# A change to a kernel

A Trainium2 kernel in Tile. Each change is traced through the code before it is run; then its result is given, and at the end why.

## The inputs

From the reference program:

~~~python
D_MODEL = 2048
BATCH = 1
SEQ = 512
DEPTH = 1
CHUNK = 64
Q_BLOCK = 2 * CHUNK
MIX_WIDTH = D_MODEL
ATTN_WIDTH = MIX_WIDTH // 2
ATTN_HEADS = 8
ATTN_HEAD_DIM = ATTN_WIDTH // ATTN_HEADS
LRU_WIDTH = MIX_WIDTH - ATTN_WIDTH
LRU_BLOCKS = 8
LRU_BLOCK_DIM = LRU_WIDTH // LRU_BLOCKS
CONV_WIDTH = 4
LRU_C = 8.0
OFF_Q = 0
OFF_K = OFF_Q + ATTN_WIDTH
OFF_V = OFF_K + ATTN_WIDTH
OFF_F = OFF_V + ATTN_WIDTH
OFF_LX = OFF_F + ATTN_HEADS
OFF_LY = OFF_LX + LRU_WIDTH
IN_COLS = OFF_LY + LRU_WIDTH
PEER_HEADS = 8
PEER_N_KEYS = 128
PEER_N_EXPERTS = PEER_N_KEYS * PEER_N_KEYS
PEER_QUERY_DIM = 256
PEER_HALF = PEER_QUERY_DIM // 2
PEER_TOPK = 16
PEER_TOKEN_BLOCK = 128
N_ADA = 6
EPS = 1e-6
kernel_name = 'hymba_fox_rglru_peer_adaln'
_drawn_inputs = setup_inputs
def setup_inputs(seed: int = 0) -> dict:
    key = jax.random.key(seed)
    ks = jax.random.split(key, 26)
    f32 = jnp.float32
    L, D = DEPTH, D_MODEL
    def nrm(k, shape, scale):
        return jax.random.normal(k, shape, f32) * scale
    a0 = jax.random.uniform(ks[12], (L, LRU_WIDTH), f32, 0.9, 0.999) ** (1.0 / LRU_C)
    return {
        'x': nrm(ks[0], (BATCH, SEQ, D), 1.0),
        'c': nrm(ks[1], (BATCH, D), 1.0),
        'w_ada': nrm(ks[2], (L, D, N_ADA * D), 0.5 * D ** -0.5),
        'b_ada': nrm(ks[3], (L, N_ADA * D), 0.01),
        'g_mix': 1.0 + nrm(ks[4], (L, D), 0.05),
        'w_in': nrm(ks[5], (L, D, IN_COLS), D ** -0.5),
        'b_f': jax.random.uniform(ks[6], (L, ATTN_HEADS), f32, 1.0, 4.0),
        'conv_w': nrm(ks[7], (L, CONV_WIDTH, LRU_WIDTH), CONV_WIDTH ** -0.5),
        'conv_b': nrm(ks[8], (L, LRU_WIDTH), 0.01),
        'lru_w_a': nrm(ks[9], (L, LRU_BLOCKS, LRU_BLOCK_DIM, LRU_BLOCK_DIM), LRU_BLOCK_DIM ** -0.5),
        'lru_b_a': nrm(ks[10], (L, LRU_WIDTH), 0.01),
        'lru_w_x': nrm(ks[11], (L, LRU_BLOCKS, LRU_BLOCK_DIM, LRU_BLOCK_DIM), LRU_BLOCK_DIM ** -0.5),
        'lru_b_x': nrm(ks[13], (L, LRU_WIDTH), 0.01),
        'lru_lambda': jnp.log(a0) - jnp.log1p(-a0),
        'g_attn_out': 1.0 + nrm(ks[14], (L, ATTN_WIDTH), 0.05),
        'g_lru_out': 1.0 + nrm(ks[15], (L, LRU_WIDTH), 0.05),
        'w_out': nrm(ks[16], (L, MIX_WIDTH, D), MIX_WIDTH ** -0.5),
        'g_ffn': 1.0 + nrm(ks[17], (L, D), 0.05),
        'peer_w_q': nrm(ks[18], (L, D, PEER_HEADS * PEER_QUERY_DIM), D ** -0.5),
        'peer_k1': nrm(ks[19], (L, PEER_HEADS, PEER_N_KEYS, PEER_HALF), PEER_HALF ** -0.5),
        'peer_k2': nrm(ks[20], (L, PEER_HEADS, PEER_N_KEYS, PEER_HALF), PEER_HALF ** -0.5),
        'peer_u': nrm(ks[21], (L, PEER_N_EXPERTS, D), D ** -0.5),
        'peer_v': nrm(ks[22], (L, PEER_N_EXPERTS, D), 1.0),
        'g_final': 1.0 + nrm(ks[23], (D,), 0.05),
    }
def setup_inputs(seed=0):
    import zlib
    import numpy as np
    out = dict(_drawn_inputs(seed))
    spreads = {}
    factors = {'conv_b': 3.893,
     'lru_b_a': 39.652,
     'lru_b_x': 8.0,
     'g_attn_out': 2.847,
     'g_lru_out': 2.672}
    for name, (base, spread) in spreads.items():
        noise = np.random.default_rng([zlib.crc32(name.encode()), seed]).standard_normal(out[name].shape)
        drawn = base * np.exp(spread * noise) if base else spread * noise
        out[name] = __import__('jax').numpy.asarray(drawn.astype(out[name].dtype))
    for name, factor in factors.items():
        out[name] = (out[name] * factor).astype(out[name].dtype)
    return out
~~~

## The kernel

This version passes the check below. Parts that the changes do not touch are left out, as marked.

~~~python
import math
from contextlib import ExitStack
import concourse.bass as bass
import concourse.tile as tile
from concourse import mybir
from concourse._compat import with_exitstack
F32 = mybir.dt.float32
F32R = mybir.dt.float32r
BF = mybir.dt.bfloat16
I32 = mybir.dt.int32
U32 = mybir.dt.uint32
AF = mybir.ActivationFunctionType
OP = mybir.AluOpType
AX = mybir.AxisListType
PSUM = bass.MemoryType.PSUM
DRAM = bass.MemoryType.DRAM
S, D, H = 512, 2048, 8
NT = S // 128
KC = D // 128
EPS = 1e-6
# ... lines 21 to 32 stand in the diff
NCOL = 0
for _n, _w in COLS:
    COFF[_n] = NCOL
    NCOL += _w
W_ORDER = [8, 0, 9, 1, 10, 2, 16, 17, 18]
for _h in range(3, 8):
    W_ORDER += [8 + _h, _h, 16 + _h]
W_LRU = [24]
for _b in range(1, 8):
    W_LRU += [24 + _b, 32 + _b - 1]
W_LRU.append(39)
# ... lines 44 to 47 left out
def program(ctx: ExitStack, tc: tile.TileContext, a):
    nc = tc.nc
    V, A, PE, G = nc.vector, nc.scalar, nc.tensor, nc.gpsimd
    def pool(stack, name, bufs=1, **kw):
        return stack.enter_context(tc.tile_pool(name=name, bufs=bufs, reuse_waits="tile", **kw))
    const = pool(ctx, "const")
    raw = pool(ctx, "raw", 4)
    hl = pool(ctx, "hl", 3)
    dram = ctx.enter_context(tc.tile_pool(name="dram", bufs=1, space=DRAM))
    cols = const.tile([128, NCOL], F32, name="cols")
# ... lines 58 to 60 left out
    jp = const.tile([128, 128], I32, name="jp")
    G.iota(jp, pattern=[[1, 128]], base=0, channel_multiplier=-1)
    ident = const.tile([128, 128], F32, name="ident")
    V.tensor_scalar(ident, jp, 0.0, None, op0=OP.is_equal)
    identb = const.tile([128, 128], BF, name="identb")
    V.tensor_scalar(identb, jp, 0.0, None, op0=OP.is_equal)
    maskb = const.tile([128, 128], BF, name="maskb")
    V.tensor_scalar(maskb, jp, 0.0, -1e30, op0=OP.is_gt, op1=OP.mult)
    iota = const.tile([128, 128], F32, name="iota")
    G.iota(iota, pattern=[[1, 128]], base=0, channel_multiplier=0, allow_small_or_imprecise_dtypes=True)
    eps = const.tile([128, 1], F32, name="eps")
    V.memset(eps, EPS)
    ones = const.tile([128, 128], F32, name="ones")
    V.memset(ones, 1.0)
    def hilo(hi, lo, src):
        A.copy(hi, src)
        V.tensor_tensor(out=lo, in0=src, in1=hi, op=OP.subtract)
    def stream(src, n=1024):
        r = raw.tile([128, 1024], F32, name="raw")
        nc.sync.dma_start(r[:, :n], src)
        hi = hl.tile([128, 1024], F32R, name="shi")
        lo = hl.tile([128, 1024], F32R, name="slo")
        hilo(hi[:, :n], lo[:, :n], r[:, :n])
        return hi, lo
    def three(ah, al, bh, bl):
        return ((ah, bh), (ah, bl), (al, bh))
    def rstd(pool, ss, n, scale):
        v = pool.tile([128, 16], F32, name="rs", tag="rs", bufs=4)[:, :n]
        A.activation(v, ss, AF.Sqrt, bias=eps, scale=scale)
        V.reciprocal(v, v)
        return v
    mod = const.tile([128, 6, 16], F32, name="mod")
# ... lines 93 to 103 stand in the diff
        return ([hp.tile([128, S], F32R, name="hh", tag=f"hh{k}") for k in range(KC)],
                [hp.tile([128, S], F32R, name="hlo", tag=f"hl{k}") for k in range(KC)])
    mix = ExitStack()
    silp = pool(mix, "silp")
    sil = silp.tile([128, D], F32, name="sil")
    nc.scalar.dma_start(sil, bass.AP(tensor=a["c"].tensor, offset=a["c"].offset, ap=[[0, 128], [1, D]]))
    A.activation(sil, sil, AF.Silu)
    araw, pro_pool = [None], [None]
    def ada(s, k):
        for half in range(2):
            r = araw[0].tile([128, 1024], F32, name="araw", bufs=7 if araw[0] is pro_pool[0] else None)
            n0 = (s * 16 + k) * 128
            nc.sync.dma_start(r, a["w_ada"][n0:n0 + 128, half * 1024:half * 1024 + 1024])
            V.scalar_tensor_tensor(out=r, in0=r, scalar=1.0, in1=sil[:, half * 1024:half * 1024 + 1024],
                                   op0=OP.mult, op1=OP.mult, accum_out=acc[:, s, k, half:half + 1])
        V.scalar_tensor_tensor(out=mod[:, s, k:k + 1], in0=acc[:, s, k, 0:1], scalar=acc[:, s, k, 1:2],
                               in1=b_ada[:, s, k:k + 1], op0=OP.add, op1=OP.add)
        if s in (1, 4):
            g = col("g_mix" if s == 1 else "g_ffn", k)
            V.scalar_tensor_tensor(out=gsc[s - 1][:, k:k + 1], in0=mod[:, s, k:k + 1], scalar=1.0, in1=g,
                                   op0=OP.add, op1=OP.mult)
    late_ada = [(s, k) for s in (2, 4, 3, 5) for k in range(16)]
    def some_ada(n):
        for _ in range(n):
# ... lines 128 to 130 left out
    def bank():
        return ps.tile([128, 512], F32, name="ps", tag="ps")
    def pbank():
        return ps.tile([128, 512], F32, name="pj", tag="pj", bufs=2)
    hh, hlo = htile()
    pacc = {}
    wfr = const.tile([128, 128], F32, name="wfr")
    nc.scalar.dma_start(wfr, a["w_f"])
    wfh = const.tile([128, 128], F32R, name="wfh")
    wfl = const.tile([128, 128], F32R, name="wfl")
    hilo(wfh, wfl, wfr)
    bf_row = const.tile([128, 8], F32, name="bf")
    nc.scalar.dma_start(bf_row, bass.AP(tensor=a["b_f"].tensor, offset=a["b_f"].offset, ap=[[0, 128], [1, 8]]))
    with tc.tile_pool(name="pro", bufs=1, reuse_waits="tile") as pro:
        araw[0] = pro_pool[0] = pro
        xT = pro.tile([128, KC, S], F32, name="xT")
        for t in range(NT):
            ts = slice(t * 128, t * 128 + 128)
            xt = pro.tile([128, D], F32, name="xt", bufs=2)
            for half in range(2):
                nc.scalar.dma_start(xt[:, half * 1024:half * 1024 + 1024], a["x"][ts, half * 1024:half * 1024 + 1024])
            junk = pro.tile([128, D], BF, name="junk")
            ss = pro.tile([128, 1], F32, name="ss", bufs=4)
            A.activation(junk, xt, AF.Square, accum_out=ss)
            r = rstd(pro, ss, 1, 1.0 / D)
            A.activation(xt, xt, AF.Copy, scale=r)
            for k4 in range(4):
                p = pbank()
# ... lines 159 to 185 left out
    def whilo(src):
        hi, lo = wt(F32R), wt(F32R)
# ... lines 188 to 191 left out
        V.tensor_scalar(mx, y, 0.0, None, op0=OP.max)
        e = wt()[:p, :n]
        V.scalar_tensor_tensor(out=e, in0=mx, scalar=-2.0, in1=y, op0=OP.mult, op1=OP.add)
        A.activation(e, e, AF.Exp)
        d = wt()[:p, :n]
        V.tensor_scalar(d, e, 2.0, None, op0=OP.add)
        V.reciprocal(d, d)
        V.tensor_tensor(out=e, in0=e, in1=d, op=OP.mult)
        V.tensor_tensor(out=d, in0=e, in1=e, op=OP.mult)
# ... lines 201 to 204 left out
        V.scalar_tensor_tensor(out=q, in0=q, scalar=1.0, in1=e, op0=OP.add, op1=OP.mult)
        V.scalar_tensor_tensor(out=q, in0=q, scalar=2.0, in1=mx, op0=OP.mult, op1=OP.add)
# ... lines 207 to 217 left out
    V.scalar_tensor_tensor(out=ny.rearrange("p (t h) -> p t h", t=NT), in0=p[:, :32].rearrange("p (t h) -> p t h", t=NT),
                           scalar=-1.0, in1=bf_row[:, None, :].to_broadcast([128, NT, 8]), op0=OP.mult, op1=OP.subtract)
    sp = log1p_exp(ny, 128, 32)
    V.tensor_scalar(sp, sp, math.sqrt(128.0), None, op0=OP.mult)
# ... lines 222 to 240 left out
        for half in range(2):
# ... lines 242 to 248 left out
    scale = 128 ** -0.5
# ... lines 250 to 272 left out
    def softmax(h, kq):
        (kh, kl), (qh, ql) = kq
        P = []
# ... lines 276 to 279 left out
        for i in (3, 2, 1, 0):
            L = (i + 1) * 128
            sl = slice(i * 128, L)
            pb, off = banks[i]
# ... lines 284 to 298 left out
    def attend(h, P, vT):
# ... lines 300 to 302 left out
        vh, vl = whilo(p)
        po = bank()
        pieces = []
        for grp in ((0,), (1, 3), (2,)):
            pt = bank()
            off = 0
# ... lines 309 to 327 left out
    for h in range(H):
# ... lines 329 to 331 left out
        P = softmax(h, kq)
        prev = (h, P, head_v(h))
    def lru_a(b):
        gr = wk.tile([128, 256], F32, name="gr", tag="gr", bufs=1)
# ... lines 336 to 349 left out
    def lru_gate(b, xc, xhl, gw):
        gp = []
        for g in range(2):
            p = bank()
            for n, (l, r) in enumerate(three(gw[:, g * 128:g * 128 + 128], gw[:, 256 + g * 128:384 + g * 128], *xhl)):
                PE.matmul(p, l, r, start=(n == 0), stop=(n == 2))
            gp.append(p)
        r_, i_ = wt(), wt()
        A.activation(r_, gp[0], AF.Sigmoid, bias=col("lru_b_a", b))
        A.activation(i_, gp[1], AF.Sigmoid, bias=col("lru_b_x", b))
        V.tensor_tensor(out=i_, in0=i_, in1=xc, op=OP.mult)
        th = wt()
        A.activation(th, r_, AF.Tanh, scale=lp[:, 0, b:b + 1])
        A.activation(r_, r_, AF.Exp, scale=lp[:, 1, b:b + 1])
        a2 = wt()
        A.activation(a2, r_, AF.Square)
        V.scalar_tensor_tensor(out=th, in0=a2, scalar=1.0, in1=th, op0=OP.add, op1=OP.mult)
        A.activation(th, th, AF.Sqrt)
        V.tensor_tensor(out=th, in0=th, in1=i_, op=OP.mult)
        hs = mp.tile([128, S], F32, name="hs", tag="m")
        V.tensor_tensor_scan(hs, r_, th, 0.0, op0=OP.mult, op1=OP.add)
        return hs
    def lru_out(b, hs, ly):
        ge = wt()
        A.activation(ge, ly, AF.Gelu_apprx_tanh)
        mg[8 + b] = hs
        V.tensor_tensor(out=hs, in0=hs, in1=ge, op=OP.mult)
        square_sum(1, mg[8 + b])
    def normalize(g, nm):
        p = bank()
        for t in range(NT):
            PE.matmul(p[:, t:t + 1], sq[g][:, t * 128:t * 128 + 128], ones[:, :1], start=True, stop=True)
        r = rstd(wk, p[:, :NT], NT, 1.0 / 1024)
        p = bank()
        for t in range(NT):
            PE.transpose(p[:, t * 128:t * 128 + 128], r[:, t:t + 1].to_broadcast([128, 128]), ident)
        rb = wt()
        A.copy(rb, p)
        for b in range(8):
            k = g * 8 + b
            V.scalar_tensor_tensor(out=mg[k], in0=mg[k], scalar=col(nm, b), in1=rb, op0=OP.mult, op1=OP.mult)
# ... lines 391 to 398 left out
            attend(*prev)
            prev = None
        hs[b] = lru_gate(b, *x)
        if b > 0:
            lru_y(b - 1)
        if b == 4:
            normalize(0, "g_attn_out")
    lru_y(7)
    mh, ml = htile()
    for k in range(8):
        hilo(mh[k], ml[k], mg[k])
# ... lines 410 to 422 stand in the diff
    x1 = {}
    ssq = const.tile([128, NT, 4], F32, name="ssq")
    for q in range(4):
        po = [bank(), bank(), bank(), pbank()]
        for k2 in range(KC // 2):
            wh, wl = stream(a["w_out"][q, k2])
            for j in range(2):
                k = k2 * 2 + j
                sl = slice(j * 512, j * 512 + 512)
                for t in range(NT):
                    ts = slice(t * 128, t * 128 + 128)
                    for i, (l, r) in enumerate(((mh[k], wh), (mh[k], wl), (ml[k], wh))):
                        PE.matmul(po[t], l[:, ts], r[:, sl], start=(k == 0 and i == 0), stop=(k == KC - 1 and i == 2))
            if q < 3:
                some_ada(1)
        for t in range(NT):
            xr = wt()
            nc.sync.dma_start(xr, a["x"][t * 128:t * 128 + 128, q * 512:q * 512 + 512])
            m = mp.tile([128, 512], F32, name="x1", tag="m")
            x1[t, q] = m
            V.tensor_tensor(out=m, in0=po[t], in1=ga1[q], op=OP.mult)
            V.tensor_tensor(out=m, in0=m, in1=xr, op=OP.add)
            nc.sync.dma_start(xspill[t, q], m)
            A.activation(xr, m, AF.Square, accum_out=ssq[:, t, q:q + 1])
    s4 = const.tile([128, NT], F32, name="s4")
    V.tensor_reduce(s4, ssq, axis=AX.X, op=OP.add)
    r4 = rstd(const, s4, NT, 1.0 / D)
    work.close()
    wh2, wl2 = htile()
    with tc.tile_pool(name="wk2", bufs=12, reuse_waits="tile") as wk2:
        for q in range(4):
            xs = []
            for t in range(NT):
                w = wk2.tile([128, 512], F32, name="w2", tag="w2")
# ... lines 457 to 462 stand in the diff
                for t in range(NT):
                    PE.transpose(p[:, t * 128:t * 128 + 128], xs[t][:, k4 * 128:k4 * 128 + 128], ident)
                f = wk2.tile([128, 512], F32, name="w2", tag="w2")
                A.activation(f, p, AF.Identity, bias=mod[:, 3, k:k + 1], scale=gsc[3][:, k:k + 1])
# ... lines 467 to 480 stand in the diff
        s2 = pool.tile([128, n], F32, name=nm, bufs=2)
        V.match_replace(s2, vals[:, 0:8], src, -3e38)
        V.max(vals[:, 8:16], s2)
        V.max_index(idx[:, 8:16], vals[:, 8:16], s2)
    def topk_tiles(pool, n):
        return (pool.tile([128, 2, H, 16], F32, name="v12", bufs=n), pool.tile([128, 2, H, 16], U32, name="i12", bufs=n),
                pool.tile([128, H, 16], F32, name="vs", bufs=n), pool.tile([128, H, 16], U32, name="ic", bufs=n))
    def topk(pool, tt, h, s1, s2):
        v12, i12, vs, ic = tt
        top16(pool, v12[:, 0, h], i12[:, 0, h], s1, 128, "mr")
        top16(pool, v12[:, 1, h], i12[:, 1, h], s2, 128, "mr")
        cd = pool.tile([128, 16, 16], F32, name="cd", bufs=2)
        V.tensor_tensor(out=cd, in0=v12[:, 0, h, :, None].to_broadcast([128, 16, 16]),
                        in1=v12[:, 1, h, None, :].to_broadcast([128, 16, 16]), op=OP.add)
        top16(pool, vs[:, h], ic[:, h], cd.rearrange("p a b -> p (a b)"), 256, "mr2")
    io16 = iota[:, None, :16]
    def decode(pool, tt):
        v12, i12, vs, ic = tt
        ab = pool.tile([128, 2, H * 16], U32, name="ab")
        icf = ic.rearrange("p h k -> p (h k)")
        V.tensor_scalar(ab[:, 0], icf, 4, None, op0=OP.logical_shift_right)
        V.tensor_scalar(ab[:, 1], icf, 15, None, op0=OP.bitwise_and)
        abf = pool.tile([128, 2, H * 16], F32, name="abf")
        V.tensor_copy(abf, ab)
        idf = pool.tile([128, 2, H, 16], F32, name="idf")
        V.tensor_copy(idf, i12)
        se = pool.tile([128, 2, H, 16], F32, name="se")
        for half in range(2):
            eq = pool.tile([128, H * 16, 16], F32, name="eq")
            V.tensor_tensor(out=eq, in0=abf[:, half, :, None].to_broadcast([128, H * 16, 16]),
                            in1=io16.to_broadcast([128, H * 16, 16]), op=OP.is_equal)
            eq4 = eq.rearrange("p (h k) m -> p h k m", h=H)
            V.tensor_tensor(out=eq4, in0=eq4, in1=idf[:, half, :, None, :].to_broadcast([128, H, 16, 16]), op=OP.mult)
            V.tensor_reduce(se[:, half], eq4, axis=AX.X, op=OP.add)
        wv = pool.tile([128, H, 16], F32, name="wv")
        V.tensor_tensor(out=wv, in0=vs, in1=vs[:, :, 0:1].to_broadcast([128, H, 16]), op=OP.subtract)
        A.activation(wv, wv, AF.Exp)
        sm = pool.tile([128, H], F32, name="sm")
        V.tensor_reduce(sm, wv, axis=AX.X, op=OP.add)
        V.reciprocal(sm, sm)
        V.tensor_tensor(out=wv, in0=wv, in1=sm[:, :, None].to_broadcast([128, H, 16]), op=OP.mult)
# ... lines 522 to 528 stand in the diff
        kh = tp.tile([128, 256], F32R, name="kh", bufs=2)
        kl = tp.tile([128, 256], F32R, name="kl", bufs=2)
        hilo(kh, kl, kr)
        sc = []
        for half in range(2):
            p = pbank()
            for hv in range(2):
                wh, wl = stream(a["w_q"][h * 2 + half, hv])
                for k8 in range(8):
                    k = hv * 8 + k8
                    for i, (l, r) in enumerate(three(wh, wl, wh2[k], wl2[k])):
                        PE.matmul(p, l[:, k8 * 128:k8 * 128 + 128], r, start=(k == 0 and i == 0),
                                  stop=(k == KC - 1 and i == 2))
            qh = tp.tile([128, S], F32R, name="qh", bufs=2)
            ql = tp.tile([128, S], F32R, name="ql", bufs=2)
            hilo(qh, ql, p)
            p = bank()
            c0 = half * 128
            for t in range(NT):
                ts = slice(t * 128, t * 128 + 128)
                for i, (l, r) in enumerate(three(qh, ql, kh, kl)):
# ... lines 550 to 796 stand in the diff
        return np.asarray(v).reshape(-1, 128).T
    c = np.ascontiguousarray
    w_in = np.asarray(i["w_in"])[0]
    blocks = np.concatenate([w_in[:, :3072], w_in[:, 3080:]], axis=1).reshape(2, 8, 128, 40, 128)
    blocks = blocks[:, :, :, W_ORDER, :]
    pro = blocks[:, :, :, :PRO, :].reshape(16, 128, PRO * 128)
    rest = blocks[:, :, :, PRO:, :].transpose(3, 0, 2, 1, 4).reshape(40 - PRO, 2, 128, 1024)
    w_f = w_in[:, 3072:3080].reshape(16, 128, 8).transpose(1, 0, 2).reshape(128, 128)
    k12 = np.concatenate([np.asarray(i["peer_k1"])[0][:, None], np.asarray(i["peer_k2"])[0][:, None]], axis=1)
    k12 = k12.transpose(0, 3, 1, 2).reshape(8, 128, 256)
    wg = np.concatenate([np.asarray(i["lru_w_a"])[0][:, None], np.asarray(i["lru_w_x"])[0][:, None]], axis=1)
    wg = wg.transpose(0, 2, 1, 3).reshape(8, 128, 256)
    return {
        "cols": c(np.concatenate([colm(np.asarray(i[n])[0]) for n, _ in COLS], axis=1)),
        "x": c(np.asarray(i["x"])[0]),
        "c": c(np.asarray(i["c"])),
        "w_ada": c(np.asarray(i["w_ada"])[0].T),
        "w_pro": c(pro),
        "w_in": c(rest),
        "w_f": c(w_f),
        "b_f": c(np.asarray(i["b_f"]).reshape(8, 1)),
        "w_gate": c(wg),
        "w_out": c(np.asarray(i["w_out"])[0].reshape(8, 2, 128, 4, 512).transpose(3, 0, 2, 1, 4).reshape(4, 8, 128, 1024)),
# ... lines 820 to 826 stand in the diff
    }
def kernel(**inputs):
    import numpy as np
    import concourse.bacc as bacc
    from concourse.bass_utils import run_bass_kernel_spmd
    arrays = layouts(inputs, np)
    nc = bacc.Bacc("TRN2", target_bir_lowering=False, num_devices=1)
    aps = {n: nc.dram_tensor(n, v.shape, mybir.dt.from_np(v.dtype), kind="ExternalInput").ap() for n, v in arrays.items()}
    aps["out"] = nc.dram_tensor("out", (1, S, D), F32, kind="ExternalOutput").ap()
    with tile.TileContext(nc, schedule_with_timeline_sim=True) as tc:
# ... lines 837 to 839 left out
~~~

## The check

Each version is built for the chip and then run in the instruction-level simulator with its race detector on. The run must end, and the outputs must be finite and agree with the reference within bounds. A version can fail by a data race, a semaphore race, a deadlock, NaN or inf, wrong values, a read of memory that it has not written, or a refusal by the build. The simulator fills memory that was never written with NaN and refuses most reads of bytes that still belong to an earlier tile. Tile gives a tile its slot at its first write; tiles of one tag take their slots in the order in which the code first writes them, while other ready work may be reordered; a deadlock over slots is found when the kernel is built.

## Change 1, to the kernel above

~~~diff
--- before.py
+++ after.py
@@ -21,12 +21,18 @@
 NB = 128
 C = 8
 PRO = 6
-ND = 3
-NDT = ND * 128
-NPRE = 46
+NX = 0
+NG = 128 + NX
+NDT = S - NG
+DT = [(0, 128 - NX), (128 - NX, 128), (256 - NX, 128)]
+NPRE = 60
 GBUF = 12
 GEB = 4
 GB = 3
+GBD = 2
+AHEAD_C = 0.2
+PUMP_D = 80
+PUMP_E = 0.95
 COLS = [("b_ada", 96), ("g_mix", 16), ("g_ffn", 16), ("g_attn_out", 8), ("g_lru_out", 8),
         ("conv_w", 32), ("conv_b", 8), ("lru_b_a", 8), ("lru_b_x", 8), ("lru_lambda", 8)]
 COFF = {}
@@ -93,11 +99,12 @@
     b_ada = cols[:, COFF["b_ada"]:COFF["b_ada"] + 96].rearrange("p (s k) -> p s k", s=6)
     gsc = {0: const.tile([128, 16], F32, name="gs1"), 3: const.tile([128, 16], F32, name="gs2")}
     acc = const.tile([128, 6, 16, 2], F32, name="acc")
-    wstage = dram.tile([ND, NB, 128, 128], F32, name="wd")
+    wst0 = dram.tile([NB, 128, 128 - NX], F32, name="wst0")
+    wst1 = dram.tile([2, NB, 128, 128], F32, name="wst1")
+    hspill2 = dram.tile([max(NX, 1), D], F32, name="hspill2")
     xspill = dram.tile([NT, 4, 128, 512], F32, name="xspill")
     gspill = dram.tile([NPRE, 128, NDT], F32, name="gspill")
     hspill = dram.tile([128, D], F32, name="hspill")
-    sspill = dram.tile([128, 2, H, 128], F32, name="sspill")
     hps = ExitStack()
     hp = pool(hps, "hp", side="right")
     def htile():
@@ -410,13 +417,13 @@
     normalize(1, "g_lru_out")
     for k in range(8, 16):
         hilo(mh[k], ml[k], mg[k])
-    def row_bcast(tiles, s, bank):
-        for q in range(4):
+    def row_bcast(tiles, s, bank, q0=0):
+        for q in range(q0, q0 + len(tiles)):
             p = bank()
             for k in range(4):
                 PE.transpose(p[:, k * 128:k * 128 + 128],
                              mod[:, s, q * 4 + k:q * 4 + k + 1].to_broadcast([128, 128]), ident)
-            A.copy(tiles[q], p)
+            A.copy(tiles[q - q0], p)
         return tiles
     some_ada(max(0, len(late_ada) - 16))
     ga1 = row_bcast([wt() for _ in range(4)], 2, bank)
@@ -457,6 +464,7 @@
                 V.tensor_scalar(w, x1[t, q], r4[:, t:t + 1], None, op0=OP.mult)
                 xs.append(w)
             pr = bank()
+            pr2 = bank() if NX else None
             for k4 in range(4):
                 k = q * 4 + k4
                 p = bank()
@@ -467,14 +475,40 @@
                 V.tensor_copy(wh2[k], f)
                 V.tensor_tensor(out=wl2[k], in0=f, in1=wh2[k], op=OP.subtract)
                 PE.transpose(pr[:, k4 * 128:k4 * 128 + 128], f[:, :128], ident)
+                if NX:
+                    PE.transpose(pr2[:NX, k4 * 128:k4 * 128 + 128], f[:, 128:NG], ident)
             hr = wk2.tile([128, 512], F32, name="w2", tag="w2")
             A.copy(hr, pr)
             nc.sync.dma_start(hspill[:, q * 512:q * 512 + 512], hr)
+            if NX:
+                hr = wk2.tile([128, 512], F32, name="w2", tag="w2")
+                A.copy(hr[:NX], pr2[:NX])
+                nc.sync.dma_start(hspill2[:, q * 512:q * 512 + 512], hr[:NX])
     mix.close()
     ffn = ExitStack()
     h2p = pool(ffn, "h2p")
     dh = [h2p.tile([128, NDT], F32R, name="dh", tag=f"dh{k}") for k in range(KC)]
     dl = [h2p.tile([128, NDT], F32R, name="dl", tag=f"dl{k}") for k in range(KC)]
+    gqs = ExitStack()
+    gq = pool(gqs, "gq", 2)
+    def ustage(b, make):
+        p = pbank()
+        for half in range(2):
+            uh, ul = stream(a["peer_u"][b, half])
+            for k8 in range(8):
+                k = half * 8 + k8
+                for i, (l, r) in enumerate(three(uh, ul, dh[k], dl[k])):
+                    PE.matmul(p[:, :NDT], l[:, k8 * 128:k8 * 128 + 128], r, start=(k == 0 and i == 0),
+                              stop=(k == KC - 1 and i == 2))
+        ge = make()
+        A.activation(ge, p[:, :NDT], AF.Gelu_apprx_tanh)
+        return ge
+    pre = [0]
+    def ahead(frac):
+        while pre[0] < min(NPRE, NPRE * frac):
+            ge = ustage(pre[0], lambda: gq.tile([128, NDT], F32, name="ge"))
+            nc.sync.dma_start(gspill[pre[0]], ge)
+            pre[0] += 1
     def top16(pool, vals, idx, src, n, nm):
         V.max(vals[:, 0:8], src)
         V.max_index(idx[:, 0:8], vals[:, 0:8], src)
@@ -522,7 +556,7 @@
         return se, wv
     tk = ExitStack()
     tp = pool(tk, "tp")
-    tts = [topk_tiles(tp, ND) for t in range(ND)]
+    tts = [topk_tiles(tp, NT) for t in range(NT)]
     for h in range(H):
         kr = tp.tile([128, 256], F32, name="kr", bufs=2)
         nc.sync.dma_start(kr, a["k12"][h])
@@ -550,247 +584,263 @@
                     PE.matmul(p[:, ts], l[:, ts], r[:, c0:c0 + 128], start=(i == 0), stop=(i == 2))
             s = tp.tile([128, S], F32, name=f"sc{half}", bufs=2)
             A.copy(s, p)
-            nc.sync.dma_start(sspill[:, half, h], s[:, :128])
             sc.append(s)
-        for t in range(ND):
-            ts = slice((t + 1) * 128, (t + 2) * 128)
+        if h == 0:
+            for k in range(KC):
+                A.copy(dh[k], wh2[k][:, NG:])
+                A.copy(dl[k], wl2[k][:, NG:])
+        for t in range(NT):
+            ts = slice(t * 128, t * 128 + 128)
             topk(tp, tts[t], h, sc[0][:, ts], sc[1][:, ts])
-        for k in range(2 * h, 2 * h + 2):
-            A.copy(dh[k], wh2[k][:, 128:])
-            A.copy(dl[k], wl2[k][:, 128:])
+        ahead(AHEAD_C * (h + 1) / H)
     hps.close()
-    GG = {}
-    def ustage(b, gelu_pool):
-        p = pbank()
-        for half in range(2):
-            uh, ul = stream(a["peer_u"][b, half])
-            for k8 in range(8):
-                k = half * 8 + k8
-                for i, (l, r) in enumerate(three(uh, ul, dh[k], dl[k])):
-                    PE.matmul(p[:, :NDT], l[:, k8 * 128:k8 * 128 + 128], r, start=(k == 0 and i == 0),
-                              stop=(k == KC - 1 and i == 2))
-        ge = gelu_pool.tile([128, NDT], F32, name="ge")
-        A.activation(ge, p[:, :NDT], AF.Gelu_apprx_tanh)
-        return ge
+    lrs = ExitStack()
+    lr = pool(lrs, "lr", side="right")
+    ew = lr.tile([128, H * 16], F32, name="ew")
+    ei = lr.tile([128, H * 16], I32, name="ei")
+    dots = lr.tile([128, H * 16], F32, name="dots")
+    hrow = lr.tile([128, D], F32, name="hrow")
+    nc.sync.dma_start(hrow, hspill)
+    if NX:
+        ew2 = lr.tile([128, H * 16], F32, name="ew2")
+        ei2 = lr.tile([128, H * 16], I32, name="ei2")
+        dots2 = lr.tile([128, H * 16], F32, name="dots2")
+        hrow2 = lr.tile([128, 512], F32, name="hrow2")
+        y02 = lr.tile([128, 512], F32, name="y02")
+        V.memset(y02, 0.0)
+        part = lr.tile([128, 1], F32, name="part")
+        blk = lr.tile([128, 128], F32, name="blk")
+        jm = lr.tile([128, 128], I32, name="jm")
+        V.tensor_scalar(jm, jp, 31, None, op0=OP.bitwise_and)
+        V.tensor_scalar(blk, jm, 0.0, None, op0=OP.is_equal)
+        for i in range(4):
+            V.memset(part[i * 32:i * 32 + 32], float(i))
+            nc.sync.dma_start(hrow2[i * 32:i * 32 + 32], hspill2[:, i * 512:i * 512 + 512])
+    gbs = ExitStack()
+    gb = [pool(gbs, "gbd", GBD, side="right")]
     ots = ExitStack()
     otp = pool(ots, "otp", side="right")
-    gq = pool(ots, "gq", 2, side="right")
     oT = []
-    pre = [0]
-    def ahead(frac):
-        while pre[0] < min(NPRE, NPRE * frac):
-            ge = ustage(pre[0], gq)
-            nc.sync.dma_start(gspill[pre[0]], ge)
-            pre[0] += 1
-    for t in range(ND):
+    def expert(se):
+        ef = otp.tile([128, H * 16], F32, name="ef")
+        V.scalar_tensor_tensor(out=ef, in0=se[:, 0].rearrange("p h k -> p (h k)"), scalar=128.0,
+                               in1=se[:, 1].rearrange("p h k -> p (h k)"), op0=OP.mult, op1=OP.add)
+        return ef
+    for t in range(NT):
         se, wv = decode(tp, tts[t])
-        p = bank()
-        o = otp.tile([128, 3, 128], F32, name="oT", bufs=ND)
-        for i, src in enumerate((se[:, 0], se[:, 1], wv)):
-            PE.transpose(p[:, i * 128:i * 128 + 128], src.rearrange("p h k -> p (h k)"), ident)
-        A.copy(o, p[:, :384].rearrange("p (i t) -> p i t", i=3))
-        oT.append(o)
-        ahead((t + 1) * 0.07)
+        if t == 0:
+            V.tensor_copy(ew, wv.rearrange("p h k -> p (h k)"))
+            V.tensor_copy(ei, expert(se))
+        else:
+            if t == 1 and NX:
+                ef = expert(se)
+                exf = otp.tile([128, H * 16], F32, name="exf")
+                for i in range(4):
+                    rs = slice(i * 32, i * 32 + 32)
+                    nc.sync.dma_start(exf[rs], ef[:NX])
+                    nc.sync.dma_start(ew2[rs], wv[:NX].rearrange("p h k -> p (h k)"))
+                V.tensor_scalar(ei2, exf, 4.0, part, op0=OP.mult, op1=OP.add)
+            p = bank()
+            o = otp.tile([128, 3, 128], F32, name="oT", bufs=3)
+            for i, src in enumerate((se[:, 0], se[:, 1], wv)):
+                PE.transpose(p[:, i * 128:i * 128 + 128], src.rearrange("p h k -> p (h k)"), ident)
+            A.copy(o, p[:, :384].rearrange("p (i t) -> p i t", i=3))
+            oT.append(o)
+        ahead(AHEAD_C + 0.05 * (t + 1))
     tk.close()
+    def fetch(src, idx, j, n, nm):
+        r = gb[0].tile([128, n], F32, name=nm)
+        G.indirect_dma_start(out=r, out_offset=None, in_=src,
+                             in_offset=bass.IndirectOffsetOnAxis(ap=idx[:, j:j + 1], axis=0))
+        return r
+    u4 = a["u_rows"].rearrange("e (p d) -> (e p) d", p=4)
+    v4 = a["v_rows"].rearrange("e (p d) -> (e p) d", p=4)
+    SG = 8
+    def side_work():
+        for j in range(H * 16):
+            r = fetch(a["u_rows"], ei, j, D, "gr")
+            V.scalar_tensor_tensor(out=r, in0=r, scalar=1.0, in1=hrow, op0=OP.mult, op1=OP.mult,
+                                   accum_out=dots[:, j:j + 1])
+            if NX:
+                r = fetch(u4, ei2, j, 512, "gr2")
+                V.scalar_tensor_tensor(out=r, in0=r, scalar=1.0, in1=hrow2, op0=OP.mult, op1=OP.mult,
+                                       accum_out=dots2[:, j:j + 1])
+            if j % SG == SG - 1:
+                sl = slice(j + 1 - SG, j + 1)
+                A.activation(dots[:, sl], dots[:, sl], AF.Gelu_apprx_tanh)
+                V.tensor_tensor(out=dots[:, sl], in0=dots[:, sl], in1=ew[:, sl], op=OP.mult)
+                if NX:
+                    p = bank()
+                    PE.matmul(p[:, :SG], blk, dots2[:, sl], start=True, stop=True)
+                    A.activation(dots2[:, sl], p[:, :SG], AF.Gelu_apprx_tanh)
+                    V.tensor_tensor(out=dots2[:, sl], in0=dots2[:, sl], in1=ew2[:, sl], op=OP.mult)
+            yield
+        for j in range(H * 16):
+            r = fetch(a["v_rows"], ei, j, D, "gr")
+            V.scalar_tensor_tensor(out=y0[0], in0=r, scalar=dots[:, j:j + 1], in1=y0[0], op0=OP.mult, op1=OP.add)
+            if NX:
+                r = fetch(v4, ei2, j, 512, "gr2")
+                V.scalar_tensor_tensor(out=y02, in0=r, scalar=dots2[:, j:j + 1], in1=y02, op0=OP.mult, op1=OP.add)
+            yield
+    y0 = [None]
+    side0 = side_work()
+    sided = [0]
+    def pump(upto):
+        while sided[0] < min(upto, 2 * H * 16):
+            next(side0)
+            sided[0] += 1
     with tc.tile_pool(name="dz", bufs=1, reuse_waits="tile") as dz:
-        for t in range(ND):
-            ws = dz.tile([128, NB, 128], F32, name="ws")
-            for t4 in range(32):
-                ahead(0.21 + 0.65 * (t * 32 + t4) / (32 * ND))
+        done = 0
+        for t in range(3):
+            ln = DT[t][1]
+            ws = dz.tile([128, NB, ln], F32, name="ws")
+            for t0 in range(0, ln, 4):
+                frac = done / NDT
+                ahead(AHEAD_C + 0.2 + (0.75 - AHEAD_C) * frac)
                 p = bank()
                 o1 = dz.tile([128, 4, 128], F32, name="o1", bufs=2)
-                t0 = t4 * 4
+                lo = 128 - ln + t0
                 V.tensor_tensor(out=o1, in0=iota[:, None, :].to_broadcast([128, 4, 128]),
-                                in1=oT[t][:, 0, t0:t0 + 4, None].to_broadcast([128, 4, 128]), op=OP.is_equal)
+                                in1=oT[t][:, 0, lo:lo + 4, None].to_broadcast([128, 4, 128]), op=OP.is_equal)
                 for j in range(4):
-                    tt = t0 + j
+                    tt = lo + j
                     o2 = dz.tile([128, 128], F32, name="o2", bufs=6)
                     V.tensor_scalar(o2, iota, oT[t][:, 1, tt:tt + 1], oT[t][:, 2, tt:tt + 1], op0=OP.is_equal, op1=OP.mult)
                     PE.matmul(p[:, j * 128:j * 128 + 128], o2, o1[:, j], start=True, stop=True)
                 A.copy(ws[:, :, t0:t0 + 4].rearrange("p i t -> p t i"), p.rearrange("p (t i) -> p t i", t=4))
+                done += 4
+                pump(int(PUMP_D * frac))
             for i in range(4):
                 sl = slice(i * 32, i * 32 + 32)
-                nc.sync.dma_start(wstage[t, sl].rearrange("i p t -> p i t"), ws[:, sl])
+                dst = wst0[sl] if t == 0 else wst1[t - 1, sl]
+                nc.sync.dma_start(dst.rearrange("i p t -> p i t"), ws[:, sl])
         ahead(1)
     ots.close()
+    gbs.close()
+    gqs.close()
     dn = ExitStack()
     yp = pool(dn, "yp")
     gp = pool(dn, "gp", GBUF)
     wp = pool(dn, "wp", 2)
-    y = yp.tile([128, ND, D], F32, name="y")
-    y0 = yp.tile([128, D], F32, name="y0")
-    V.memset(y0, 0.0)
+    yT = yp.tile([128, KC, NDT], F32, name="yT")
+    y0[0] = yp.tile([128, D], F32, name="y0")
+    V.memset(y0[0], 0.0)
+    gbs = ExitStack()
+    gb[0] = pool(gbs, "gbe", GB, side="right")
+    GG = {}
     def gtile(b):
         if b < NPRE:
             ge = wp.tile([128, NDT], F32, name="ge", bufs=GEB)
             nc.sync.dma_start(ge, gspill[b])
         else:
-            class P:
-                def tile(self, *a_, **k_):
-                    return wp.tile(*a_, bufs=GEB, **k_)
-            ge = ustage(b, P())
-        w = wp.tile([128, ND, 128], F32, name="w")
-        nc.sync.dma_start(w, wstage[:, b].rearrange("t p c -> p t c"))
-        V.tensor_tensor(out=ge, in0=ge, in1=w.rearrange("p t c -> p (t c)"), op=OP.mult)
+            ge = ustage(b, lambda: wp.tile([128, NDT], F32, name="ge", bufs=GEB))
+        w = wp.tile([128, NDT], F32, name="w")
+        n0 = DT[0][1]
+        nc.sync.dma_start(w[:, :n0], wst0[b])
+        nc.sync.dma_start(w[:, n0:].rearrange("p (t c) -> p t c", t=2), wst1[:, b].rearrange("t p c -> p t c"))
+        V.tensor_tensor(out=ge, in0=ge, in1=w, op=OP.mult)
         gh = gp.tile([128, NDT], F32R, name="gh")
         gl = gp.tile([128, NDT], F32R, name="gl")
         hilo(gh, gl, ge)
         GG[b] = (gh, gl)
-    def vstage(c, q):
-        ys = [bank() for _ in range(ND)]
-        for b2 in range(C // 2):
-            vh, vl = stream(a["peer_v"][c * C // 2 + b2, q])
-            for j in range(2):
-                gh, gl = GG[c * C + b2 * 2 + j]
-                sl = slice(j * 512, j * 512 + 512)
-                for t in range(ND):
-                    ts = slice(t * 128, t * 128 + 128)
-                    for i, (l, r) in enumerate(((gh, vh), (gh, vl), (gl, vh))):
-                        PE.matmul(ys[t], l[:, ts], r[:, sl], start=(b2 == 0 and j == 0 and i == 0),
-                                  stop=(b2 == C // 2 - 1 and j == 1 and i == 2))
-                side.send(None)
-        for t in range(ND):
-            dst = y[:, t, q * 512:q * 512 + 512]
-            if c == 0:
-                V.tensor_copy(dst, ys[t])
-            else:
-                V.tensor_tensor(out=dst, in0=dst, in1=ys[t], op=OP.add)
-    sides = ExitStack()
-    late = pool(sides, "late")
-    def side_work():
-        ew = late.tile([128, H * 16], F32, name="ew")
-        ei = late.tile([128, H * 16], I32, name="ei")
-        with tc.tile_pool(name="tp0", bufs=1, reuse_waits="tile") as tp0:
-            tt = topk_tiles(tp0, 1)
-            yield
-            for h in range(H):
-                s12 = tp0.tile([128, 2, 128], F32, name="s12", bufs=2)
-                nc.sync.dma_start(s12, sspill[:, :, h])
-                topk(tp0, tt, h, s12[:, 0], s12[:, 1])
-                yield
-                yield
-            se, wv = decode(tp0, tt)
-            V.tensor_copy(ew, wv.rearrange("p h k -> p (h k)"))
-            V.scalar_tensor_tensor(out=ei, in0=se[:, 0].rearrange("p h k -> p (h k)"), scalar=128.0,
-                                   in1=se[:, 1].rearrange("p h k -> p (h k)"), op0=OP.mult, op1=OP.add)
-            yield
-        gb = pool(sides, "gb", GB)
-        hrow = late.tile([128, D], F32, name="hrow")
-        nc.sync.dma_start(hrow, hspill)
-        dots = late.tile([128, H * 16], F32, name="dots")
-        SG = 8
-        def fetch(src, j):
-            r = gb.tile([128, D], F32, name="gr")
-            G.indirect_dma_start(out=r, out_offset=None, in_=src,
-                                 in_offset=bass.IndirectOffsetOnAxis(ap=ei[:, j:j + 1], axis=0))
-            return r
-        n = H * 16 // SG
-        for g in range(n + 1):
-            for s in range(SG):
-                if g < n:
-                    j = g * SG + s
-                    r = fetch(a["u_rows"], j)
-                    V.scalar_tensor_tensor(out=r, in0=r, scalar=1.0, in1=hrow, op0=OP.mult, op1=OP.mult,
-                                           accum_out=dots[:, j:j + 1])
-                    yield
-                if g > 0:
-                    j = (g - 1) * SG + s
-                    r = fetch(a["v_rows"], j)
-                    V.scalar_tensor_tensor(out=y0, in0=r, scalar=dots[:, j:j + 1], in1=y0, op0=OP.mult, op1=OP.add)
-                    yield
-            if g < n:
-                sl = slice(g * SG, g * SG + SG)
-                A.activation(dots[:, sl], dots[:, sl], AF.Gelu_apprx_tanh)
-                V.tensor_tensor(out=dots[:, sl], in0=dots[:, sl], in1=ew[:, sl], op=OP.mult)
-        while True:
-            yield
-    side0 = side_work()
-    NSIDE = 1 + 2 * H + 1 + 2 * H * 16 + 8
-    NPUMP = (NB // C - 1) * 4 * C
-    class Side:
-        def __init__(self):
-            self.k = 0
-            self.n = 0
-        def send(self, _):
-            self.k += 1
-            while self.n * NPUMP < self.k * NSIDE:
-                next(side0)
-                self.n += 1
-    side = Side()
+    def vpass(c, dp):
+        ys = [bank() for _ in range(2)]
+        for b4 in range(C // 4):
+            vh, vl = stream(a["peer_v"][c * C // 4 + b4, dp])
+            for j in range(4):
+                gh, gl = GG[c * C + b4 * 4 + j]
+                for dd in range(2):
+                    sl = slice(j * 256 + dd * 128, j * 256 + dd * 128 + 128)
+                    for i, (l, r) in enumerate(((vh, gh), (vh, gl), (vl, gh))):
+                        PE.matmul(ys[dd][:, :NDT], l[:, sl], r, start=(b4 == 0 and j == 0 and i == 0),
+                                  stop=(b4 == C // 4 - 1 and j == 3 and i == 2))
+        return ys
     NCH = NB // C
-    ssf = const.tile([128, NT, 4], F32, name="ssf")
     for b in range(C):
         gtile(b)
+    steps = (NCH - 1) * 8
     for c in range(NCH - 1):
-        for q in range(4):
-            for b in range((c + 1) * C + q * C // 4, (c + 1) * C + (q + 1) * C // 4):
-                gtile(b)
-            vstage(c, q)
-    while side.n < NSIDE:
-        side.n += 1
-        next(side0)
-    sides.close()
-    fin = pool(dn, "fin")
-    ga2 = row_bcast([fin.tile([128, 512], F32, name="ga", bufs=4) for _ in range(4)], 5, pbank)
-    gf = fin.tile([128, D], F32, name="gf")
-    nc.scalar.dma_start(gf, bass.AP(tensor=a["g_final"].tensor, offset=a["g_final"].offset, ap=[[0, 128], [1, D]]))
-    def pre_out(t, q, yq):
-        xr = fin.tile([128, 512], F32, name="xr", bufs=4)
-        nc.sync.dma_start(xr, xspill[t, q])
-        V.tensor_tensor(out=yq, in0=yq, in1=ga2[q], op=OP.mult)
-        V.tensor_tensor(out=yq, in0=yq, in1=xr, op=OP.add)
+        for dp in range(8):
+            gtile((c + 1) * C + dp)
+            ys = vpass(c, dp)
+            pump(PUMP_D + int((2 * H * 16 - PUMP_D) * (c * 8 + dp + 1) / (steps * PUMP_E)) + 1)
+            for dd in range(2):
+                k = dp * 2 + dd
+                if c == 0:
+                    V.tensor_copy(yT[:, k], ys[dd][:, :NDT])
+                else:
+                    V.tensor_tensor(out=yT[:, k], in0=yT[:, k], in1=ys[dd][:, :NDT], op=OP.add)
+                if c == NCH - 2:
+                    V.tensor_scalar(yT[:, k], yT[:, k], mod[:, 5, k:k + 1], None, op0=OP.mult)
+    pump(2 * H * 16)
+    gbs.close()
+    fin = pool(dn, "fin", side="right")
+    ssf = const.tile([128, NT, 4], F32, name="ssf")
+    z = [y0[0]] + [fin.tile([128, D], F32, name=f"z{t}") for t in range(3)]
+    if NX:
+        for i in range(4):
+            nc.sync.dma_start(z[1][128 - NX:, i * 512:i * 512 + 512], y02[i * 32:i * 32 + 32])
+    def rows(t, ap, q):
+        if t != 1 or not NX:
+            return [(slice(0, 128), slice(t * 128, t * 128 + 128))]
+        return [(slice(0, 128 - NX), slice(NG, 256)), (slice(128 - NX, 128), slice(128, NG))]
+    def load_x(t, q):
+        xr = fin.tile([128, 512], F32, name="xr", bufs=3)
+        for ps_, ts in rows(t, xr, q):
+            nc.sync.dma_start(xr[ps_], xspill[t, q, ts.start - t * 128:ts.stop - t * 128])
         return xr
-    def post_out(t, q, yq, junk):
-        A.activation(junk, yq, AF.Square, accum_out=ssf[:, t, q:q + 1])
-        V.tensor_tensor(out=yq, in0=yq, in1=gf[:, q * 512:q * 512 + 512], op=OP.mult)
-    def write_out(t, yt):
+    def close_out(t, q, gf, junk):
+        qs = slice(q * 512, q * 512 + 512)
+        A.activation(junk, z[t][:, qs], AF.Square, accum_out=ssf[:, t, q:q + 1])
+        V.tensor_tensor(out=z[t][:, qs], in0=z[t][:, qs], in1=gf, op=OP.mult)
+    def write_out(t):
         ss = fin.tile([128, 1], F32, name="fss", bufs=4)
         V.tensor_reduce(ss, ssf[:, t], axis=AX.X, op=OP.add)
         r = rstd(fin, ss, 1, 1.0 / D)
         for half in range(2):
             hs_ = slice(half * 1024, half * 1024 + 1024)
             if half:
-                A.activation(yt[:, hs_], yt[:, hs_], AF.Copy, scale=r)
+                A.activation(z[t][:, hs_], z[t][:, hs_], AF.Copy, scale=r)
             else:
-                V.tensor_scalar(yt[:, hs_], yt[:, hs_], r, None, op0=OP.mult)
-            nc.sync.dma_start(a["out"][0, t * 128:t * 128 + 128, hs_], yt[:, hs_])
+                V.tensor_scalar(z[t][:, hs_], z[t][:, hs_], r, None, op0=OP.mult)
+            for ps_, ts in rows(t, None, 0):
+                nc.sync.dma_start(a["out"][0, ts, hs_], z[t][ps_, hs_])
     c = NCH - 1
     for q in range(4):
         qs = slice(q * 512, q * 512 + 512)
-        jk = [pre_out(t + 1, q, y[:, t, qs]) for t in range(ND)]
-        ys = [bank() for _ in range(ND)]
-        tiles = [(c * C + b2 * 2 + j, b2, j) for b2 in range(C // 2) for j in range(2)]
-        vv = {}
-        def mm(t, b, b2, j):
-            if b2 not in vv:
-                vv[b2] = stream(a["peer_v"][c * C // 2 + b2, q])
-            vh, vl = vv[b2]
-            gh, gl = GG[b]
-            sl = slice(j * 512, j * 512 + 512)
-            ts = slice(t * 128, t * 128 + 128)
-            for i, (l, r) in enumerate(((gh, vh), (gh, vl), (gl, vh))):
-                PE.matmul(ys[t], l[:, ts], r[:, sl], start=(b2 == 0 and j == 0 and i == 0),
-                          stop=(b2 == C // 2 - 1 and j == 1 and i == 2))
-        cut = 4 if q == 3 else 8
-        for u in tiles[:cut]:
-            for t in range(ND):
-                mm(t, *u)
-        for t in range(ND):
-            for u in tiles[cut:]:
-                mm(t, *u)
-        for t in range(ND):
-            yq = y[:, t, qs]
-            xr = jk[t]
-            V.tensor_tensor(out=xr, in0=ys[t], in1=ga2[q], op=OP.mult)
-            V.tensor_tensor(out=yq, in0=yq, in1=xr, op=OP.add)
-            post_out(t + 1, q, yq, xr)
+        ga = fin.tile([128, 512], F32, name="ga")
+        row_bcast([ga], 5, pbank, q)
+        gf = fin.tile([128, 512], F32, name="gf", bufs=2)
+        nc.sync.dma_start(gf, bass.AP(tensor=a["g_final"].tensor, offset=a["g_final"].offset + q * 512, ap=[[0, 128], [1, 512]]))
+        xr = load_x(0, q)
+        V.tensor_tensor(out=z[0][:, qs], in0=z[0][:, qs], in1=ga, op=OP.mult)
+        V.tensor_tensor(out=z[0][:, qs], in0=z[0][:, qs], in1=xr, op=OP.add)
+        close_out(0, q, gf, xr)
+        if q == 3:
+            write_out(0)
+        if NX:
+            es = slice(128 - NX, 128)
+            V.tensor_tensor(out=z[1][es, qs], in0=z[1][es, qs], in1=ga[es], op=OP.mult)
+        xs = [load_x(t, q) for t in range(1, NT)]
+        for dp in (2 * q, 2 * q + 1):
+            ys = vpass(c, dp)
+            for dd in range(2):
+                k = dp * 2 + dd
+                V.scalar_tensor_tensor(out=yT[:, k], in0=ys[dd][:, :NDT], scalar=mod[:, 5, k:k + 1], in1=yT[:, k],
+                                       op0=OP.mult, op1=OP.add)
+        for t in range(1, NT):
+            off, ln = DT[t - 1]
+            p = bank()
+            for k4 in range(4):
+                PE.transpose(p[:ln, k4 * 128:k4 * 128 + 128], yT[:, q * 4 + k4, off:off + ln], ident)
+            V.tensor_tensor(out=z[t][:ln, qs], in0=p[:ln], in1=xs[t - 1][:ln], op=OP.add)
+            if ln < 128:
+                V.tensor_tensor(out=z[t][ln:, qs], in0=z[t][ln:, qs], in1=xs[t - 1][ln:], op=OP.add)
+            close_out(t, q, gf, xs[t - 1])
             if q == 3:
-                write_out(t + 1, y[:, t, :])
-        yq = y0[:, qs]
-        post_out(0, q, yq, pre_out(0, q, yq))
-        if q == 3:
-            write_out(0, y0)
+                write_out(t)
     dn.close()
+    lrs.close()
     ffn.close()
 def layouts(i, np):
     def colm(v):
@@ -820,7 +870,7 @@
         "w_q": c(np.asarray(i["peer_w_q"])[0].reshape(2, 8, 128, 16, 128).transpose(3, 0, 2, 1, 4).reshape(16, 2, 128, 1024)),
         "k12": c(k12),
         "peer_u": c(np.asarray(i["peer_u"])[0].reshape(NB, 128, 2, 8, 128).transpose(0, 2, 4, 3, 1).reshape(NB, 2, 128, 1024)),
-        "peer_v": c(np.asarray(i["peer_v"])[0].reshape(NB // 2, 2, 128, 4, 512).transpose(0, 3, 2, 1, 4).reshape(NB // 2, 4, 128, 1024)),
+        "peer_v": c(np.asarray(i["peer_v"])[0].reshape(NB // 4, 4, 128, 8, 256).transpose(0, 3, 2, 1, 4).reshape(NB // 4, 8, 128, 1024)),
         "u_rows": c(np.asarray(i["peer_u"])[0]),
         "v_rows": c(np.asarray(i["peer_v"])[0]),
         "g_final": c(np.asarray(i["g_final"]).reshape(1, D)),
~~~

### Trace

1. The diff in order.
- Constants: `ND` is gone. `NX = 0` gives `NG` = 128, `NDT` = 384 and `DT = [(0,128),(128,128),(256,128)]`. `NPRE` goes from 46 to 60. `GBD` = 2, `AHEAD_C`, `PUMP_D` = 80 and `PUMP_E` are new.
- DRAM: `wstage` becomes `wst0` and `wst1`, `hspill2` is added, `sspill` goes.
- `row_bcast` gains `q0`. Branches under `if NX` are dead.
- Pool `gq` (2 x `ge`) moves to the left stack, ahead of `tp`. `ustage` and `ahead` move up with it.
- `tts` holds `NT` = 4 sets; `dh`/`dl` are filled at `h == 0`; all four token tiles get `topk` and `decode`.
- `lr`, `gbd` and `otp` are on the right. The generator `side_work` is now driven by `pump`.
- `y` becomes the transposed `yT`; `vstage` becomes `vpass` with V as stationary operand; `peer_v` is relaid.
- The ending is rewritten around `fin` on the right, with `z1` to `z3`.

2. Constants and `row_bcast`. The old call passes four tiles, so `q` runs 0..3 and `tiles[q - 0]` is unchanged. The new call `row_bcast([ga], 5, pbank, q)` runs one trip and writes `tiles[0]`. This closes.

3. Is `dh` written before `ahead` reads it? At `h == 0` the copies `A.copy(dh[k], wh2[k][:, NG:])` take columns 128..511, 384 wide, for all 16 k. They precede `ahead(0.2 * 1 / 8)`, whose limit is 60 x 0.025 = 1.5, so blocks 0 and 1 are made there. At h = 7 the limit is 12. `ahead(1)` closes at 60 = `NPRE`, so every `gspill[b]` read in `gtile` has been written.

4. Tokens. `tts[0]` feeds `ew` and `ei`; t = 1..3 append three `oT` tiles, with `bufs=3`. In `dz`, `oT[0]` is token tile 1 and goes to `wst0`; t = 1, 2 go to `wst1[0]` and `wst1[1]`. `gtile` loads columns 0..127 from `wst0[b]` and 128..383 from `wst1[:, b]`. `lo = 128 - 128 + t0` runs 0..124. The indices agree.

5. Generator. In `dz` the last `frac` is 380/384, and `int(80 * 0.9896)` = 79, so items 0..78 run with `gbd`. All are u rows, so `y0[0]`, still `None`, is not touched. Item 79 runs later with `gb[0]` reassigned to `gbe`, and closes its group of eight there. Item 128, the first v row, comes after `V.memset(y0[0], 0.0)`. Item 255 is finished before `gbs.close()`. This closes.

6. Does `vpass` compute the same product? The new layout is `reshape(NB // 4, 4, 128, 8, 256)` transposed to [32, 8, 128, 4 x 256]. The row index `c * 2 + b4` and slice `j * 256 + dd * 128` select block `c * 8 + b4 * 4 + j` and features `dp * 256 + dd * 128`. The stationary operand is [128 experts, 128 features] and the moving one [128, 384], giving 384 fp32 columns, 1536 of a 2048-byte bank. `start` falls on the first matmul of each bank and `stop` on the last. The first 15 chunks are scaled by `mod[:, 5, k]` at `c == NCH - 2`, and the last chunk adds `ys * mod`. The operand `ys` is the only PSUM tensor in each Vector instruction. This closes.

7. Could `gp` with 12 slots deadlock? At dp = 4..7 the ninth to sixteenth live blocks would be needed, so four `gh` writes wait for `vpass(c, 7)`. The waiting blocks hold four `ge` tiles, and `GEB` = 4. Those matmuls wait for none of the four `gh` writes, so the slots are released. No cycle appears.

8. Stack order. Right: `hp` closes, then `lr`, `gbd`, `otp` open and close from the top; later `gbe` closes before `fin`. Left: `h2p`, `gq`, `tp`; `tp` closes, `dz` closes, then `gq`. Last-in first-out holds on both sides.

9. Space, tail phase. Limit: the Trainium skill's SBUF page leaves about 208 KiB per partition after the DMA scratch.
- Printed `const` tiles, small ones padded: `cols` 832; `jp`, `ident`, `iota`, `ones` 2048; `identb` and `maskb` 512; `eps` 32; `mod` 384; `gs1`, `gs2` 128; `acc` 768; the three `wf` tiles 1536; `bf` 32; `ssq`, `s4`, `rs`, `ssf` 416. Sum 6,688.
- `raw` 4 x 4096 = 16,384; `hl` 2 x 3 x 4096 = 24,576.
- `h2p` 32 x 1536 = 49,152, open until `ffn.close()`.
- `yp`: `yT` 24,576 + `y0` 8,192 = 32,768.
- `gp` 12 x 2 x 1536 = 36,864; `wp` 4 x 1536 + 2 x 1536 = 9,216.
- These give 175,648. `lr`, open until `lrs.close()`, adds 3 x 512 + 8,192 = 9,728, making 185,376.
- With `gbe` (3 x 8192) the main phase is 209,952, which fits.
- `fin` holds `z1..z3` 24,576, `xr` 3 x 2048 = 6,144, `ga` 2,048, `gf` 4,096, `fss` 128 and `rs` 256: 37,248.
- Total 222,624, which is about 9,800 over. Every pool counted is still open: `dn` holds `yp`, `gp`, `wp` and `fin`.

10. Does the old tail test the same sum? It closed `sides` and had 175,648 + `ga` 8,192 + `gf` 8,192 + `xr` 8,192 + 384 = 200,608, which fits. The new tail adds three full rows and keeps `lr`.

11. Space while `hp` and `tp` coexist. Common 47,648 + `hp` 65,536 + `h2p` 49,152 = 162,336. The old `tp` is 9,216 (`tts`) + 2,048 + 4,096 + 8,192 + 8,192 + 5,120 (`mr`, `mr2`, `cd`) + 12,832 (decode) = 49,696, total 212,032, about 800 under the limit. The new version adds a fourth `tts` set, 3,072, and `gq`, 3,072: 218,176, over by 5,184. If decode tags are placed only when reached, after `hps.close()`, this phase needs 205,344 and fits. So this site depends on how a pool is sized; the tail does not, since all its tags coexist.

12. Ending, apart from space. `xr` with `bufs=3`: tile 0's `xr` is released by `close_out(0, ...)`, then three loads for t = 1..3 use the slots in order. `transpose` of `yT[:, k, off:off + 128]` gives [128, 128]. Row ranges for t != 1 or NX = 0 are whole tiles. No fault here.

13. Weighing. Indices, ordering, PSUM use and the generator close. The tail space does not: 222,624 bytes of simultaneously open pools against about 212,992, and the `tp` phase may overflow earlier. The remaining doubt is whether the builder's real limit, or its treatment of open pools, is looser than that sum; 222,624 is still below the 224 KiB of physical SBUF. The forecast is a refusal at the build for lack of SBUF.

Verdict before the run: the build refuses it (chance of passing: 35 in 100).

### Result

The version was refused by the build.

~~~text
ValueError: Not enough space for pool "tp" with 51.53125 kb per partition, max_allocated=0 in MemoryType.SB. There was 46.3125 kb per partition left
  Pool allocated at kernel.py:58
  line 887, in kernel: program(tc, aps)
~~~

## Trying a fix

Step 11 found it: `tp` needs 49,696 + 3,072 = 52,768 bytes, the message's 51.53125 kb, against 46.3125 kb (47,424) left, so decode's tags do count. Decode needs its own pool after `hps.close()`; step 9's tail must shrink too, by closing the idle `wp` and single-buffering `gf`.

~~~diff
--- before.py
+++ after.py
@@ -595,4 +595,5 @@
         ahead(AHEAD_C * (h + 1) / H)
     hps.close()
+    dc = pool(tk, "dc")
     lrs = ExitStack()
     lr = pool(lrs, "lr", side="right")
@@ -628,5 +629,5 @@
         return ef
     for t in range(NT):
-        se, wv = decode(tp, tts[t])
+        se, wv = decode(dc, tts[t])
         if t == 0:
             V.tensor_copy(ew, wv.rearrange("p h k -> p (h k)"))
@@ -722,5 +723,6 @@
     yp = pool(dn, "yp")
     gp = pool(dn, "gp", GBUF)
-    wp = pool(dn, "wp", 2)
+    wps = ExitStack()
+    wp = pool(wps, "wp", 2)
     yT = yp.tile([128, KC, NDT], F32, name="yT")
     y0[0] = yp.tile([128, D], F32, name="y0")
@@ -775,4 +777,5 @@
     pump(2 * H * 16)
     gbs.close()
+    wps.close()
     fin = pool(dn, "fin", side="right")
     ssf = const.tile([128, NT, 4], F32, name="ssf")
@@ -811,5 +814,5 @@
         ga = fin.tile([128, 512], F32, name="ga")
         row_bcast([ga], 5, pbank, q)
-        gf = fin.tile([128, 512], F32, name="gf", bufs=2)
+        gf = fin.tile([128, 512], F32, name="gf")
         nc.sync.dma_start(gf, bass.AP(tensor=a["g_final"].tensor, offset=a["g_final"].offset + q * 512, ap=[[0, 128], [1, 512]]))
         xr = load_x(0, q)
~~~

`tp` falls to 39,936 bytes against 47,424. The message leaves 165,184 for `h2p` and all later pools: the decode phase keeps 28,960, the main phase 2,880. The tail drops 9,216 for `wp` and 2,048 for `gf`, leaving 1,472. No later line uses `wp`, and each `gf` is released before the next is needed. The thin tail and a race or value fault never reached so far are the risks. Chance of passing: 72 in 100.

The patched version passed the check.

The build now places every pool and the check passes, which confirms that `tp` fits without decode's tiles; the patched version was not run on a chip. The patch cures the fault and gives up only the second `gf` slot, so each `g_final` load waits for the last `close_out` of the previous `q`. Neither tail edit was tested alone. By the message's 165,184 bytes the tail without them needs 174,976, over by 9,792, and closing `wp` alone would leave it 576 over. `lr`, idle there while `NX` is 0, is another place to free.

## Why change 1 failed

The message's request equals the sum of every tag in `tp`, decode's 12,832 bytes included, although `decode` runs only after `hps.close()`. So a pool takes room for all its tags at once, and tags used late count against the pools open when it is placed. Before the change three `topk_tiles` sets and a `gq` opened only after `hps.close()` kept this phase about 800 bytes under the limit by the printed tiles.

On a chip. The build refuses this version, so no program exists and nothing reaches a chip.

The trace in hindsight. The forecast of a refusal was right, but step 11 left its site open on a guess, "depends on how a pool is sized"; the result settles that decode's tags count. Its "over by 5,184" is 160 bytes short of the message's shortfall. Step 13 ranked the tail first, but `tp` is met first.

Step 7 is false in one place: "the ninth to sixteenth live blocks" at dp = 4..7 are the thirteenth to sixteenth.

Step 9's 222,624 recounts correctly, but no run reached that tail unpatched. The patched version takes 9,216 for `wp` and 2,048 for `gf` off it, leaving 211,360 by the printed tiles; its pass fits that sum without proving the overflow.

To carry over. When a change adds tiles to a pool or opens another pool before it, sum every tag the pool ever holds, those used late included, against all pools open when it is opened.
